# A change to a kernel

A Trainium2 kernel in raw Bass. Each change is traced through the code before it is run; then its result is given, and at the end why.

## The inputs

From the reference program:

~~~python
D_MODEL = 1024
BATCH = 1
SEQ = 256
DEPTH = 1
MEM_LEN = 256
NORM_EPS = 1e-6
SSD_HEAD_DIM = 64
SSD_HEADS = D_MODEL // SSD_HEAD_DIM
SSD_INNER = SSD_HEADS * SSD_HEAD_DIM
SSD_GROUPS = 4
SSD_HEADS_PER_GROUP = SSD_HEADS // SSD_GROUPS
SSD_STATE = 128
SSD_CONV = 4
SSD_CHUNK = 128
SSD_CONV_CH = SSD_INNER + 2 * SSD_GROUPS * SSD_STATE
FOX_HEAD_DIM = 128
FOX_HEADS = D_MODEL // FOX_HEAD_DIM
FOX_INNER = FOX_HEADS * FOX_HEAD_DIM
Q_BLOCK = 128
N_BRANCH = 2
IN_SPLITS = (SSD_INNER, SSD_CONV_CH, SSD_HEADS, FOX_INNER, FOX_INNER, FOX_INNER, FOX_HEADS, N_BRANCH * D_MODEL)
IN_COLS = sum(IN_SPLITS)
X_HEADS = 4
X_HEAD_DIM = D_MODEL // X_HEADS
N_EXPERTS = 32
TOP_K = 4
D_EXPERT = D_MODEL
SWIGLU_ALPHA = 1.702
SWIGLU_LIMIT = 7.0
EXPERT_BLOCK = 128
kernel_name = 'hybrid_ssd_fox_moe_layer'
~~~

The reference program's inputs, by name, type and shape:

~~~text
x: float32 [1, 256, 1024]
mem: float32 [1, 256, 1024]
norm_mix_g: float32 [1, 1024]
w_in: float32 [1, 1024, 8216]
conv_w: float32 [1, 4, 2048]
conv_b: float32 [1, 2048]
dt_bias: float32 [1, 16]
a_log: float32 [1, 16]
d_skip: float32 [1, 16]
ssd_norm_g: float32 [1, 1024]
w_ssd_branch: float32 [1, 1024, 1024]
b_forget: float32 [1, 8]
w_fox_branch: float32 [1, 1024, 1024]
b_gates: float32 [1, 2, 1024]
w_out: float32 [1, 1024, 1024]
norm_cross_g: float32 [1, 1024]
norm_mem_g: float32 [1, 1024]
w_cross_q: float32 [1, 1024, 1024]
w_cross_kv: float32 [1, 1024, 2048]
w_cross_o: float32 [1, 1024, 1024]
norm_ffn_g: float32 [1, 1024]
w_router: float32 [1, 1024, 32]
b_router: float32 [1, 32]
w_expert_in: float32 [1, 32, 1024, 2048]
b_expert_in: float32 [1, 32, 2048]
w_expert_out: float32 [1, 32, 1024, 1024]
b_expert_out: float32 [1, 32, 1024]
norm_final_g: float32 [1024]
~~~

## The kernel

This version passes the check below. Parts that the changes do not touch are left out, as marked.

~~~python
from contextlib import ExitStack
import numpy as np
import concourse.bass as bass
from concourse import mybir
D = 1024
S = 256
P = 128
KT = D // P
TB = S // P
SSD_H, SSD_P = 16, 64
SSD_G = 4
FOX_H = 8
X_H, X_D = 4, 256
NE, TOPK = 32, 4
DE = 1024
SLOTS = 64
MAX_EXTRA = S // SLOTS - 1
MAX_ITEMS = NE + TOPK * S // SLOTS
NI = 64
CHUNKS = 6
SLOTS_W = 10
ROUND = 5
EPS = 1e-6
LIMIT, ALPHA = 7.0, 1.702
NO_SLOT = 4096.0
MASKED = -1e30
FOX_SCALE = 128 ** -0.5
X_SCALE = X_D ** -0.5
C_Z, C_XBC, C_DT, C_Q, C_K, C_V, C_F, C_G = 0, 1024, 3072, 3088, 4112, 5136, 6160, 6168
def layer_program(nc, x, mem, norm_mix_g, w_in, conv_w, conv_b, dt_bias, a_log, d_skip, ssd_norm_g,
                  w_ssd, b_forget, w_fox, b_gates, w_out, norm_cross_g, norm_mem_g, w_cq, w_ckv, w_co,
                  norm_ffn_g, w_router, b_router, w_ein, b_ein, w_eout, b_eout, norm_final_g, out):
    f32, f32r, i32, u32 = mybir.dt.float32, mybir.dt.float32r, mybir.dt.int32, mybir.dt.uint32
    ALU = mybir.AluOpType
    ACT = mybir.ActivationFunctionType
    AX = mybir.AxisListType
    units = []
    def add(name, w, col0, *numbers):
        for n in numbers:
            units.append((name, n, w[:, col0 + 256 * n:col0 + 256 * (n + 1)]))
    win = w_in[0]
    add("xbc", win, C_XBC, *range(8))
    add("z", win, C_Z, *range(4))
    add("q", win, C_Q, *range(4))
    add("k", win, C_K, *range(4))
    add("v", win, C_V, *range(4))
    add("gate", win, C_G, *range(8))
    add("ssd", w_ssd[0], 0, *range(4))
    add("fox", w_fox[0], 0, *range(4))
    add("ck", w_ckv[0], 0, 0)
    add("out", w_out[0], 0, *range(4))
    add("ck", w_ckv[0], 0, 1, 2, 3)
# ... lines 53 to 55 left out
    NU = len(units)
    ON_ACT = {"xbc", "z", "q", "gate", "cq"}
    BY_TOKEN = {"v", "cv"}
    def unit(name, n):
        return next(u for u, (a, b, _) in enumerate(units) if (a, b) == (name, n))
    def drained(u):
        act = units[u][0] in ON_ACT
        return act, sum((units[v][0] in ON_ACT) == act for v in range(u + 1))
    SPLIT = {"u": 0, "yssd": 4, "mu": 8, "merged": 12, "u2": 16}
    SSD_FILL = {}
    for h_, n_ in zip((0, 1, 3, 4, 5, 7, 8, 9, 11, 12, 13, 15), range(12)):
        SSD_FILL[h_] = (("q", "k", "v")[n_ // 4], n_ % 4)
    FOX_FILL = {h_: ("gate", h_ + 1) for h_ in range(1, 7)} | {7: ("ssd", 0), 8: ("ssd", 1)}
    PJ = 3
    with ExitStack() as ctx:
        def sb(name, shape, dt=f32):
            return ctx.enter_context(nc.sbuf_tensor(name, shape, dt))
        def sem(name):
            return ctx.enter_context(nc.semaphore(name))
        PAGE = 2048
        arena = sb("arena", [P, 25 * PAGE])
        arena_at = nc.sbuf_base - 4 * 25 * PAGE
        def page(n, count=PAGE, at=0):
            return arena[:, n * PAGE + at:n * PAGE + at + count]
        def tiles(ap, n):
            return ap.rearrange("p (c t) -> p c t", c=n)
        def rounded(name, first, shape):
            return nc.alloc_sbuf_tensor_at(name, shape, f32r, offset=arena_at + 4 * PAGE * first)
        xin = tiles(page(0), TB)
        memin = tiles(page(1), TB)
        xb = tiles(page(2, 16 * 260), 16)
        cbm = tiles(page(4, 1536, 64), SSD_G)
        PT = page(4, 384, 64)
        xc = tiles(page(5, 2 * PAGE), 16)
        zs = tiles(page(8), KT)
        xdt = tiles(page(9), TB)
        qT, kT, V = tiles(page(0), KT), tiles(page(1), KT), tiles(page(7), TB)
        dm = [page(2, 384, 384 * j) for j in range(4)]
        ytmp = [page(3, 256, 256 * j) for j in range(2)]
        gate = tiles(page(2, 2 * PAGE), 16)
        merged = tiles(page(5), KT)
        mtmp = tiles(page(0), KT)
        ft = [page(4, 384, 448 + 384 * j) for j in range(2)]
        negc = page(4, 384, 1216)
        kxT, Vx, qx = tiles(page(6), KT), tiles(page(7), TB), tiles(page(20), KT)
        xp = [page(21, 512, 512 * j) for j in range(2)]
        xPT = page(21, 512, 1024)
        w_raw = nc.alloc_sbuf_tensor_at("w_raw", [P, 2, KT, 256], f32, offset=arena_at + 4 * PAGE * 14)
        raw_w = [w_raw[:, j, :, :] for j in range(2)]
        w_hi = rounded("w_hi", 12, [P, 4, KT, P])
        w_lo = rounded("w_lo", 10, [P, 4, KT, P])
        splits = {}
        for name, first in (("A", 16), ("B", 18), ("C", 8)):
            splits[name] = [rounded(f"{name}_{part}", first + j, [P, KT, S]) for j, part in enumerate(("hi", "lo"))]
        A_, B_, C_ = splits["A"], splits["B"], splits["C"]
        muT = tiles(page(20), KT)
        sq = tiles(page(21), KT)
        xtok = tiles(page(21), TB)
        hT = tiles(page(22), KT)
        uT = tiles(page(23), KT)
        def w_at(at, n):
            return page(12, n, at)
        xgs, xgT, glu, sig, lin, actT, ys = (w_at(512 * j, 512) for j in range(7))
        sgT, sg = w_at(3584, 256), w_at(3840, 256)
        outsb = tiles(page(1), TB)
        late = page(24)
        fmask = late[:, 0:384]
        c_g = late[:, 384:512]
        late_at = arena_at + 4 * 24 * PAGE
        acT = [nc.alloc_sbuf_tensor_at(f"acT_{part}", [24, S], f32r, offset=late_at + 4 * at)
               for part, at in (("hi", 512), ("lo", 1792))]
        dfT = late[0:24, 1536:1792]
        wdf = late[:, 768:960].rearrange("p (k n) -> p k n", k=KT)
        prow = late[:, 1024:1152]
        prow2 = late[0:16, 1152:1280]
        raw, sp, af = (tiles(late[:, at:at + 48], TB) for at in (1280, 1328, 1376))
        dt = tiles(late[:, 1424:1456], TB)
        alog, dall = late[:, 1456:1472], late[:, 1472:1488]
        dsk, bdf = late[:, 1488:1496], late[:, 1496:1520]
        W_AT = (0, 2, 4, 6, 8, 10, 23, 18, 14, 16)
        prow3 = late[0:4, 1536:1792]
        b1raw = sb("b1raw", [P, 2, 512])
        b1p = sb("b1p", [P, 2, 512], f32r)
        gfin = b1raw[:, :, :].rearrange("p a b -> p (a b)")
        halves = sb("halves", [P, P])
        selb = sb("selb", [P, P], f32r)
        pe1x = sb("pe1x", [P, NI])
        ident = sb("ident", [P, P])
        ident_r = sb("ident_r", [24, 24], f32r)
        tri = sb("tri", [P, 384])
        c_d = sb("c_d", [P, P])
        c_s = sb("c_s", [P, P])
        eps = sb("eps", [P, 1])
        prm = sb("prm", [P, 144])
        brt = sb("brt", [P, NE])
        wrt = sb("wrt", [P, KT, NE])
        actok = sb("actok", [P, TB, 24])
        st = sb("st", [P, TB])
        gst = sb("gst", [P, TB, SSD_G])
        mx = sb("mx", [P, 2, 2])
        warm = st[:, 0:1]
        rsum = sb("rsum", [P, 2, 2])
        rinv = sb("rinv", [P, 2, 2])
        iota = sb("iota", [P, 2, NI])
        iotai = sb("iotai", [P, 2, NI], i32)
        islot = sb("islot", [P, 2, NI])
        ifurther = sb("ifurther", [NE, 2, NI])
        fulls = sb("fulls", [NE, MAX_EXTRA])
        rowi = sb("rowi", [P, 1], i32)
        rowf = sb("rowf", [P, 1])
        table_at = iter(range(0, PAGE, 64))
        def table(n, rows=P):
            at = [next(table_at) for _ in range(n)][0]
            return page(20, 64 * n, at)[0:rows, :]
        def by_block(ap):
            return ap.rearrange("p (b n) -> p b n", b=TB)
        lg, em, msk, gt, posm = (by_block(table(1)) for _ in range(5))
        chosen_at = table(4)
        chosen = chosen_at.rearrange("p (b k e) -> p b k e", b=TB, k=TOPK)
        posT, lgT = chosen_at[0:NE, :], table(4, NE)
        pe2, pb2 = table(1, NE), table(1, NE)
        table(1)
        b2 = page(20, 16 * 64)
        gtT, pe1 = table(4, NE), table(1, NE)
        ipos = by_block(table(2))
        igate = by_block(table(2))
        sel = table(2)
        v8 = sb("v8", [P, TB, 8])
        i8 = sb("i8", [P, TB, 8], u32)
        i8f = sb("i8f", [P, TB, 8])
        smal = sb("smal", [P, TB, 4])
        ec = sb("ec", [NE, 8])
        meta = sb("meta", [1, NI + 1], i32)
        ps = ctx.enter_context(nc.psum_tensor("ps", [P, 8, 512], f32))
        CW, CB, G_MIX, G_CROSS, G_MEM, G_FFN, G_SSD, B_GATE = 0, 64, 80, 88, 96, 104, 112, 120
        ld_xs = [sem("ld_x0"), sem("ld_x1")]
        ld_mem, ld_prm, ld_small = sem("ld_mem"), sem("ld_prm"), sem("ld_small")
        w_loaded = [sem("w_loaded0"), sem("w_loaded1")]
        w_hi_ready, w_lo_ready = sem("w_hi_ready"), sem("w_lo_ready")
        w_done = sem("w_done")
        a_hi_ready, a_lo_ready = sem("a_hi_ready"), sem("a_lo_ready")
        act_drained, dve_drained = sem("act_drained"), sem("dve_drained")
        consts, ld_skip, dsk_ready = sem("consts"), sem("ld_skip"), sem("dsk_ready")
        pool_chain, dve_chain, act_chain = sem("pool_chain"), sem("dve_chain"), sem("act_chain")
        prm_psum, prm_ready = sem("prm_psum"), sem("prm_ready")
        tr_psum, tr_copied, tr_squared = sem("tr_psum"), sem("tr_copied"), sem("tr_squared")
        squared = sem("squared")
        sq_summed = sem("sq_summed")
        ms_psum, ms_root, st_ready, ms_rows, normed, normed_tiles = (sem("ms_psum"), sem("ms_root"), sem("st_ready"),
                                                       sem("ms_rows"), sem("normed"), sem("normed_tiles"))
        df_psum, df_raw, df_soft, df_ready = sem("df_psum"), sem("df_raw"), sem("df_soft"), sem("df_ready")
        cum_psum, cum_ready = sem("cum_psum"), sem("cum_ready")
        conv_begun, conved, xc_ready = sem("conv_begun"), sem("conved"), sem("xc_ready")
        dft_psum, dft_ready = sem("dft_psum"), sem("dft_ready")
        xdt_psum, xdt_ready = sem("xdt_psum"), sem("xdt_ready")
        cb_psum, cb_ready = sem("cb_psum"), sem("cb_ready")
        sb_psum, s_diff, s_exp, s_mt, sy_psum = (sem("sb_psum"), sem("s_diff"), sem("s_exp"),
                                                 sem("s_mt"), sem("sy_psum"))
        y_read, gated, gsq = sem("y_read"), sem("gated"), sem("gsq")
        gms_psum, g_root, gst_ready, g_rows, y_normed = (sem("gms_psum"), sem("g_root"), sem("gst_ready"),
# ... lines 216 to 236 left out
        ld_g = sem("ld_g")
        e_loaded = [sem(f"e_loaded{s}") for s in range(SLOTS_W)]
        e_used = sem("e_used")
        sel_ready, sg_ready, selb_ready = sem("sel_ready"), sem("sg_ready"), sem("selb_ready")
        h_psum, glu_ready, sig_ready, act_ready = (sem("h_psum"), sem("glu_ready"),
# ... lines 242 to 248 left out
        acc_done, f_sq, f_root, out_ready, stored = (sem("acc_done"), sem("f_sq"), sem("f_root"),
                                                     sem("out_ready"), sem("stored"))
        def e_chunk(expert, s):
            if s < 4:
                return w_ein[0, expert, 256 * s:256 * (s + 1), :].rearrange("(p c) n -> p (c n)", c=2)
            return w_eout[0, expert, 512 * (s - 4):512 * (s - 3), :].rearrange("(p c) n -> p (c n)", c=4)
        def e_slot(b):
            return page(W_AT[b], 2 * PAGE)
        block = ctx.enter_context(nc.Block())
        @block.sync
        def _(sp_):
# ... lines 260 to 262 left out
            def load(u):
                if u >= 2:
                    sp_.wait_ge(w_lo_ready, 2 * (u - 1))
                sp_.dma_start(raw_w[u % 2], units[u][2].rearrange("(k p) n -> p k n", p=P)).then_inc(w_loaded[u % 2], 16)
            def piece(n, h):
                cols = slice(PAGE * h, PAGE * (h + 1))
                sp_.dma_start(e_slot(n)[:, cols], e_chunk(n // CHUNKS, n % CHUNKS)[:, cols]).then_inc(e_loaded[n], 16)
            load(0)
            load(1)
# ... lines 272 to 278 left out
            sp_.dma_start(dall[:, :], d_skip[0].partition_broadcast(P)).then_inc(ld_skip, 16)
            sp_.dma_start(wrt[:, :, :], w_router[0].rearrange("(k p) n -> p k n", p=P)).then_inc(ld_small, 16)
            for u in range(2, unit("out", 3)):
                load(u)
                if u < 6:
                    rows = slice(32 * (u - 2), 32 * (u - 1))
                    sp_.dma_start(b1raw[rows, :, :], b_ein[0].rearrange("e (b h j) -> e b h j", b=2, h=2)[:, :, (u - 2) // 2, :]).then_inc(ld_b1, 16)
            sp_.wait_ge(a_lo_ready, SPLIT["merged"] + 4)
            ahead = [(0, 0), (0, 1), (1, 0), (1, 1), (2, 0), (2, 1), (6, 0), (6, 1)]
            for u in range(unit("out", 3), unit("cv", 1)):
                load(u)
                if ahead:
                    if ahead[0] == (6, 0):
                        sp_.wait_ge(a_lo_ready, SPLIT["u2"] + 4)
                    piece(*ahead.pop(0))
            load(unit("cv", 1))
            sp_.wait_ge(w_done, 2 * unit("cq", 3) + 2)
            piece(4, 0)
            load(unit("cv", 2))
            piece(4, 1)
            for u in range(unit("cv", 3), unit("co", 2)):
                load(u)
            sp_.wait_ge(xo_psum, X_H)
            load(unit("co", 2))
            piece(3, 0)
            load(unit("co", 3))
            piece(3, 1)
            for h in range(2):
                piece(7, h)
            sp_.wait_ge(w_lo_ready, 2 * NU)
            for h in range(2):
                piece(8, h)
            sp_.wait_ge(w_done, 2 * NU)
            for n in (5, 9):
                for h in range(2):
                    piece(n, h)
            sp_.wait_ge(item_psum, 2)
            sp_.dma_start(b2[0:NE, :], b_eout[0]).then_inc(ld_b2, 16)
            def refill(n, r):
                at = r + SLOTS_W
                sp_.wait_ge(e_used, n + 2)
                sp_.dma_start(e_slot(r % SLOTS_W), e_chunk(n_expert(n, r) + at // CHUNKS, at % CHUNKS)).then_inc(e_loaded[r % SLOTS_W], 16)
            def n_expert(n, r):
                return (n - r) // CHUNKS if isinstance(n, int) else ROUND * turn_
            sp_.wait_ge(b1_ready, 2)
            sp_.dma_start(gfin, norm_final_g.partition_broadcast(P)).then_inc(ld_g, 16)
            PER = CHUNKS * ROUND
            TURNS = (CHUNKS * NE - SLOTS_W) // PER
            with sp_.Fori(0, TURNS) as turn_:
                for r in range(PER):
                    refill(PER * turn_ + r, r)
            for r in range(CHUNKS * NE - SLOTS_W - PER * TURNS):
                refill(PER * TURNS + r, r)
            sp_.wait_ge(meta_ready, 1)
            n_items = sp_.value_load(meta[0:1, NI:NI + 1], min_val=NE, max_val=MAX_ITEMS)
            with sp_.If(n_items > NE):
                with sp_.Fori(NE, n_items) as i:
                    e = sp_.value_load(meta[0:1, bass.ds(i, 1)], min_val=0, max_val=NE - 1)
                    for s in range(CHUNKS):
                        sp_.wait_ge(e_used, CHUNKS * i + (s - 4))
                        sp_.dma_start(e_slot(s + 2), e_chunk(e, s)).then_inc(e_loaded[s + 2], 16)
            for tb in range(TB):
                for half in range(2):
                    cols = slice(512 * half, 512 * (half + 1))
                    sp_.wait_ge(out_ready, 2 * tb + half + 1)
                    sp_.dma_start(out[0, tb * P:(tb + 1) * P, cols], outsb[:, tb, cols]).then_inc(stored, 16)
            sp_.wait_ge(stored, 16 * 2 * TB)
        @block.gpsimd
        def _(pool):
            done = [0]
            def link(ins):
                done[0] += 1
                ins.then_inc(pool_chain, 1)
                pool.wait_ge(pool_chain, done[0])
            nc.gpsimd.memset(ident[:, :], 0.0).then_inc(pool_chain, 1)
            nc.gpsimd.memset(tri[:, :], 1.0).then_inc(pool_chain, 1)
            nc.gpsimd.memset(fmask[:, :], 0.0).then_inc(pool_chain, 1)
            done[0] = 3
            pool.wait_ge(pool_chain, 3)
            nc.gpsimd.affine_select(out=ident[:, :], in_=ident[:, :], compare_op=ALU.not_equal, fill=1.0,
                                    base=0, pattern=[[-1, P]], channel_multiplier=1).then_inc(consts, 1)
            nc.gpsimd.memset(c_d[:, :], 1.0 / D).then_inc(consts, 1)
            nc.gpsimd.memset(eps[:, :], EPS).then_inc(consts, 1)
            for at in (0, 256):
                nc.gpsimd.affine_select(out=tri[:, at:at + P], in_=tri[:, at:at + P], compare_op=ALU.is_ge,
                                        fill=0.0, base=0, pattern=[[1, P]], channel_multiplier=-1).then_inc(consts, 1)
                nc.gpsimd.affine_select(out=fmask[:, at:at + P], in_=fmask[:, at:at + P], compare_op=ALU.is_ge,
                                        fill=MASKED, base=0, pattern=[[-1, P]], channel_multiplier=1).then_inc(consts, 1)
            nc.gpsimd.memset(c_g[:, :], 1.0 / 256).then_inc(consts, 1)
            nc.gpsimd.memset(c_s[:, :], -float(SLOTS)).then_inc(consts, 1)
            link(nc.gpsimd.iota(iotai[:, :, :], pattern=[[0, 2], [1, NI]], base=0, channel_multiplier=0))
# ... lines 370 to 375 left out
            for h in range(2):
                rows = slice(64 * h, 64 * (h + 1))
                link(nc.gpsimd.memset(halves[rows, rows], 1.0))
            nc.gpsimd.tensor_scalar(islot[:, :, :], iota[:, :, :], -NO_SLOT, None, ALU.add).then_inc(pool_chain, 1)
            for b in range(2):
# ... lines 381 to 386 left out
            for j in range(2):
                rows = slice(64 * j, 64 * (j + 1))
                nc.gpsimd.tensor_copy(dsk[rows, :], dall[rows, j:SSD_H:2]).then_inc(dsk_ready, 1)
                pool.wait_ge(dsk_ready, j + 1)
            pool.wait_ge(ld_small, 16 * 7)
            pool.wait_ge(prm_ready, 1)
            nc.gpsimd.tensor_tensor(wrt[:, :, :], wrt[:, :, :],
                                    prm[:, G_FFN:G_FFN + KT].unsqueeze(2).to_broadcast([P, KT, NE]),
                                    ALU.mult).then_inc(wrt_ready, 1)
# ... lines 396 to 408 left out
        def _(pe):
            mm = nc.tensor.matmul
            idn = ident[:, :]
            def transposes(src, n):
                for j in range(4):
                    if n:
                        pe.wait_ge(tr_copied, 4 * (n - 1) + j + 1)
                    elif j % 2 == 0:
                        pe.wait_ge(ld_xs[j // 2], 16)
                    for c in (2 * j, 2 * j + 1):
                        for tb in range(TB):
                            at = (c % 2) * S + tb * P
                            last = nc.tensor.transpose(ps[:, 4 + j, at:at + P], src[:, tb, c * P:(c + 1) * P], idn)
                    last.then_inc(tr_psum, 1)
            def mean_squares(squares, count, summed=0):
                for c in range(KT):
                    if summed and 1 <= c <= 5:
                        continue
                    if summed and c == 0:
                        pe.wait_ge(sq_summed, summed)
                    elif c % 2 == 0:
                        pe.wait_ge(squares, count + c // 2 + 1)
                    for tb in range(TB):
                        last = mm(ps[:, 3, 508 + tb:509 + tb], sq[:, c, tb * P:(tb + 1) * P], c_d[:, 0:1],
                                  start=(c == 0 and tb == 0), stop=(c == KT - 1), skip_group_check=True)
                last.then_inc(ms_psum, 1)
            def inverse_rows(n):
                pe.wait_ge(st_ready, n + 1)
                for tb in range(TB):
                    last = mm(ps[:, 3, tb * P:(tb + 1) * P], st[:, tb:tb + 1].to_broadcast([P, P]), idn,
                              start=True, stop=True)
                last.then_inc(ms_rows, 1)
            def project(name, n, act, ready=None, between=None):
                u = unit(name, n)
                a_hi, a_lo = act
                if u >= PJ:
                    on_act, count = drained(u - PJ)
                    pe.wait_ge(act_drained if on_act else dve_drained, count)
                def tile_ready(k):
                    if ready and k % ready[2] == 0:
                        pe.wait_ge(ready[0], ready[1] + k // ready[2] + 1)
                for j in range(2):
                    o = ps[:, u % PJ, j * 256:(j + 1) * 256]
                    if name in BY_TOKEN:
                        pe.wait_ge(w_lo_ready, 2 * u + 2)
                        slots, rows = slice(2 * (u % 2), 2 * (u % 2) + 2), slice(j * P, (j + 1) * P)
                        for k in range(KT):
                            wh, wl = w_hi[:, slots, k, :], w_lo[:, slots, k, :]
                            mm(o, a_hi[:, k, rows], wh, start=(k == 0), stop=False)
                            mm(o, a_hi[:, k, rows], wl, start=False, stop=False)
                            last = mm(o, a_lo[:, k, rows], wh, start=False, stop=(k == KT - 1))
                    else:
                        pe.wait_ge(w_lo_ready, 2 * u + j + 1)
                        s = (2 * u + j) % 4
# ... lines 463 to 468 left out
                        if j == 0:
                            last.then_inc(w_done, 1)
                            if between:
                                between()
                last.then_inc(w_done, 2 if name in BY_TOKEN else 1)
            pe.wait_ge(consts, 2)
            transposes(xin, 0)
# ... lines 476 to 529 left out
            def running_sum(bank, r):
                row = ident_r[0:24, r:r + 1].to_broadcast([24, P])
                mm(ps[:, bank, 0:S], row, acT[0][:, :], start=True, stop=False)
                return mm(ps[:, bank, 0:S], row, acT[1][:, :], start=False, stop=True)
            for h in range(SSD_H + 2):
                if h < SSD_H:
                    if h < 2:
                        pe.wait_ge(cb_ready, h + 1)
                    else:
                        pe.wait_ge(s_diff, 2 * (h - 1))
                    running_sum(4 + h % 2, h).then_inc(sb_psum, 1)
                if h in SSD_FILL:
                    project(*SSD_FILL[h], A_)
                if h >= 3 and h % 2 == 1:
                    c = (h - 3) // 2
                    if c < 2:
                        pe.wait_ge(cb_ready, SSD_G)
                    else:
                        pe.wait_ge(y_read, c - 1)
                    for keys in range(TB):
                        for y in (2 * c, 2 * c + 1):
# ... lines 551 to 554 left out
                            if keys == 0:
                                mm(o[:, 0:S], x_y, dm[y % 4][:, 0:S], start=True, stop=False)
                            else:
                                mm(o[:, P:S], x_y, dm[y % 4][:, S:384], start=False, stop=True).then_inc(sy_psum, 1)
            def scores(h):
                if h >= 1:
                    pe.wait_ge(f_score, 4 * h)
                running_sum(4, SSD_H + h)
                mm(ps[:, 6 + h % 2, 0:P], qT[:, h, 0:P], kT[:, h, 0:P], start=True, stop=True)
                mm(ps[:, 6 + h % 2, P:384], qT[:, h, P:S], kT[:, h, :], start=True, stop=True).then_inc(f_psum, 1)
            pe.wait_ge(s_diff, 2 * SSD_H)
            pe.wait_ge(y_read, 7)
            on_act, count = drained(unit("k", 3))
            pe.wait_ge(dve_drained, count)
            pe.wait_ge(act_drained, drained(unit("q", 3))[1])
            scores(0)
# ... lines 571 to 588 left out
            for h in range(1, FOX_H + 1):
                if FOX_FILL[h][0] == "gate":
                    project(*FOX_FILL[h], A_)
                else:
                    project(*FOX_FILL[h], B_, (a_lo_ready, SPLIT["yssd"], 2))
                if h == 1:
# ... lines 595 to 658 left out
            def logits(n):
                for c in (2 * n, 2 * n + 1):
                    last = mm(ps[0:NE, 0, 0:S], wrt[:, c, :], hT[:, c, :], start=(c == 0), stop=(c == KT - 1))
                return last
            def by_token(c):
                for tb in range(TB):
                    last = mm(ps[:, 4 + 2 * tb + c // 4, (c % 4) * P:(c % 4 + 1) * P],
                              hT[:, c, tb * P:(tb + 1) * P], idn, start=(c % 4 == 0), stop=False,
                              skip_group_check=True)
                    if c % 4 == 3:
                        last.then_inc(tok_psum, 1)
            def pair(n):
                pe.wait_ge(dve_drained, drained(unit("co", n))[1])
                if n == 1:
                    pe.wait_ge(wrt_ready, 1)
                    logits(0)
                if n >= 1:
                    logits(n)
                by_token(2 * n)
                by_token(2 * n + 1)
# ... lines 679 to 694 left out
            def keep_clock(bank, n):
                for _ in range(n):
                    mm(ps[:, bank, 0:S], idn, tri[:, 0:S], start=True, stop=True)
# ... lines 698 to 729 left out
            def gather(i1):
                pe.wait_ge(sel_ready, 2 * i1)
                for tb in range(TB):
                    for half in range(2):
                        last = mm(ps[64 * half:64 * (half + 1), 2, :], sel[:, 64 * tb:64 * (tb + 1)],
                                  xtok[:, tb, 512 * half:512 * (half + 1)], start=(tb == 0), stop=(tb == TB - 1))
                last.then_inc(xg_psum, 1)
            def gathered_transposes(i1):
                pe.wait_ge(xg_copied, i1)
                for m in range(4):
                    at = 256 * (m // 2)
                    last = nc.tensor.transpose(ps[:, 2, m * P:(m + 1) * P], xgs[:, at + m % 2:at + 256:2], idn)
                last.then_inc(xgt_psum, 1)
            def scatter(each=None):
                for tb in range(TB):
                    for half in range(2):
                        rows = slice(64 * half, 64 * (half + 1))
                        last = mm(ps[:, 4 + 2 * tb + half, :], sgT[rows, tb * P:(tb + 1) * P], ys[rows, :],
                                  start=False, stop=bool(each), skip_group_check=True)
                    if each:
                        last.then_inc(each, 1)
                return last
            def bias(b):
                mm(ps[:, b, :], selb[:, :], b1p[:, b, :], start=True, stop=False, skip_group_check=True)
# ... lines 754 to 763 left out
            n_items = pe.value_load(meta[0:1, NI:NI + 1], min_val=NE, max_val=MAX_ITEMS)
            def item(i, slots, loads):
                pe.wait_ge(xgt_ready, i + 1)
                for s in range(4):
                    pe.wait_ge(e_loaded[slots[s]], loads[s])
                    w = e_slot(slots[s])
                    for c in range(2):
                        for b in range(2):
                            for half in range(2):
                                at = 2048 * c + b * DE + 512 * half
                                last = mm(ps[64 * half:64 * (half + 1), b, :], xg_cols[:, 2 * (s % 2) + c, s // 2, :],
                                          w[:, at:at + 512], start=False, stop=(s == 3 and c == 1), skip_group_check=True)
                    last.then_inc(h_psum if s == 3 else e_used, 2 if s == 0 else 1)
                pe.wait_ge(y_ready, i + 1)
                pe.wait_ge(sgt_ready, i + 1)
                scatter().then_inc(e_used, 1)
                gather(i + 2)
                pe.wait_ge(sg_ready, 2 * i + 2)
                for tb in range(TB):
                    last = nc.tensor.transpose(ps[:, 3, tb * P:(tb + 1) * P], sg[:, tb * P:(tb + 1) * P], idn)
                last.then_inc(sgt_psum, 1)
                pe.wait_ge(act_ready, i + 1)
                for m in range(4):
                    last = nc.tensor.transpose(ps[:, 0, m * P:(m + 1) * P], lin[:, m:512:4], idn)
                last.then_inc(at_psum, 1)
                gathered_transposes(i + 2)
                pe.wait_ge(selb_ready, i + 2)
                bias(1)
                pe.wait_ge(at_ready, i + 1)
                bias(0)
                pe.wait_ge(sgt_ready, i + 2)
                for s in range(4, 6):
                    pe.wait_ge(e_loaded[slots[s]], loads[s])
                    w = e_slot(slots[s])
                    for c in range(4):
                        for half in range(2):
                            at = D * c + 512 * half
                            last = mm(ps[64 * half:64 * (half + 1), 3, :], at_cols[:, c, s - 4, :], w[:, at:at + 512],
                                      start=(s == 4 and c == 0), stop=(s == 5 and c == 3))
                    last.then_inc(e_used if s < 5 else y_psum, 1)
            def turn(n, count):
                for j in range(count):
                    at = [CHUNKS * j + s for s in range(CHUNKS)]
                    item(ROUND * n + j, [a % SLOTS_W for a in at], [16 * (3 * n + (a // SLOTS_W + 2)) for a in at])
            FULL = NE // ROUND
            EARLY = FULL // 2
            with pe.Fori(0, EARLY) as n:
                turn(n, ROUND)
            pe.wait_ge(ld_b2, 16)
            for j in range(4):
                mm(ps[:, 4 + j, :], gtT[:, (j // 2) * P:(j // 2 + 1) * P], b2[0:NE, (j % 2) * 512:(j % 2 + 1) * 512],
                   start=False, stop=False, skip_group_check=True)
            with pe.Fori(EARLY, FULL) as n:
                turn(n, ROUND)
            turn(FULL, NE - ROUND * FULL)
            with pe.If(n_items > NE):
                with pe.Fori(NE, n_items) as i:
                    item(i, range(2, 2 + CHUNKS), [16 * i - 16 * (NE - 21)] * CHUNKS)
            pe.wait_ge(y_ready, n_items + 1)
            scatter(acc_done)
        @block.scalar
        def _(act):
            A = nc.scalar.activation
            done = [0]
            def link(ins):
                done[0] += 1
                ins.then_inc(act_chain, 1)
                act.wait_ge(act_chain, done[0])
            def squares(n, src):
                for tb in range(TB):
                    A(page(21, D, D * tb), src[:, tb, :], ACT.Square, accum_out=smal[:, tb, 2:3]).then_inc(tr_squared, 1)
            def root(n):
                act.wait_ge(*((tr_squared, 2 * n + 2) if n < 2 else (ms_psum, n - 1)))
                if n:
                    act.wait_ge(st_ready, n)
                    act.wait_ge(ms_rows, n)
                if n < 2:
                    A(st[:, :], smal[:, :, 2], ACT.Sqrt, scale=1.0 / D, bias=eps[:, :]).then_inc(ms_root, 1)
                else:
                    A(st[:, :], ps[:, 3, 508:508 + TB], ACT.Sqrt, bias=eps[:, :]).then_inc(ms_root, 1)
            def split_weights(u):
                if u == NU:
                    return
                act.wait_ge(w_loaded[u % 2], 16 * (u // 2 + 1))
                for j in range(2):
                    p = 2 * u + j
                    if p >= 4:
                        act.wait_ge(w_done, p - 3)
                    A(w_hi[:, p % 4, :, :], raw_w[u % 2][:, :, j * P:(j + 1) * P], ACT.Copy).then_inc(w_hi_ready, 1)
            def split_act(name, src, dst, ready, count, step):
                for j in range(4):
                    act.wait_ge(ready, count + step * (j + 1))
                    A(dst[0][:, 2 * j:2 * j + 2, :], src[:, 2 * j:2 * j + 2, :], ACT.Copy).then_inc(a_hi_ready, 1)
            def silu(n):
                for c in (2 * n, 2 * n + 1):
                    act.wait_ge(conved, c + 1)
                    A(xc[:, c, :], xc[:, c, :], ACT.Silu, bias=prm[:, CB + c:CB + c + 1]).then_inc(xc_ready, 1)
            def step(name, n):
                split_weights(unit(name, n) + 1)
                drain(name, n)
            def drain(name, n):
                u = unit(name, n)
                if name not in ON_ACT:
                    return
                act.wait_ge(w_done, 2 * u + 2)
                bank = ps[:, u % PJ, :]
# ... lines 870 to 876 left out
                elif name == "cq":
                    ins = A(qx[:, 2 * n:2 * n + 2, :], two, ACT.Copy, scale=X_SCALE)
                else:
                    for j in range(2):
                        c = 2 * n + j
# ... lines 882 to 939 left out
            def exps(h):
                act.wait_ge(f_score, 4 * h + 4)
                t = ft[h % 2]
                A(t[:, 0:P], t[:, 0:P], ACT.Exp, bias=mx[:, h % 2, 0:1], accum_out=rsum[:, h % 2, 0:1]).then_inc(f_exp, 1)
                A(t[:, P:384], t[:, P:384], ACT.Exp, bias=mx[:, h % 2, 1:2], accum_out=rsum[:, h % 2, 1:2]).then_inc(f_exp, 1)
# ... lines 945 to 950 left out
            def gate_sigmoid(branch):
                tiles_ = slice(8 * branch, 8 * branch + 8)
                A(gate[:, tiles_, :], gate[:, tiles_, :], ACT.Sigmoid).then_inc(gate_sig, 1)
# ... lines 954 to 985 left out
            def pair_square(name, n):
                act.wait_ge(dve_drained, drained(unit(name, n))[1])
                A(sq[:, 2 * n:2 * n + 2, :], hT[:, 2 * n:2 * n + 2, :], ACT.Square).then_inc(squared, 1)
# ... lines 989 to 1025 left out
            def tokens(tb):
                for half in range(2):
                    act.wait_ge(tok_psum, 2 * half + 2)
                    A(xtok[:, tb, 512 * half:512 * (half + 1)], ps[:, 4 + 2 * tb + half, :], ACT.Copy,
                      scale=st[:, tb:tb + 1]).then_inc(tok_ready, 1)
            act.wait_ge(st_ready, 4)
# ... lines 1032 to 1040 left out
            def gathered_copy(i1):
                act.wait_ge(xg_psum, i1)
                A(xgs, ps[:, 2, :], ACT.Copy).then_inc(xg_copied, 1)
            gathered_copy(1)
            act.wait_ge(meta_ready, 1)
            n_items = act.value_load(meta[0:1, NI:NI + 1], min_val=NE, max_val=MAX_ITEMS)
            with act.Fori(0, n_items) as i:
                act.wait_ge(glu_ready, i + 1)
                A(sig, glu, ACT.Sigmoid, scale=ALPHA).then_inc(sig_ready, 1)
# ... lines 1050 to 1064 left out
        def _(dve):
            V_ = nc.vector
            done = [0]
            def link(ins):
                done[0] += 1
                ins.then_inc(dve_chain, 1)
                dve.wait_ge(dve_chain, done[0])
            def inverse(n):
                dve.wait_ge(ms_root, n + 1)
                V_.reciprocal(st[:, :], st[:, :]).then_inc(st_ready, 1)
            def split_act(name, src, dst, j):
                dve.wait_ge(a_hi_ready, SPLIT[name] + j + 1)
                pair = slice(2 * j, 2 * j + 2)
                V_.tensor_tensor(dst[1][:, pair, :], src[:, pair, :], dst[0][:, pair, :].bitcast(f32),
                                 ALU.subtract).then_inc(a_lo_ready, 1)
# ... lines 1080 to 1095 left out
            def copies(n, dst):
                for j in range(4):
                    dve.wait_ge(tr_psum, 4 * n + j + 1)
                    V_.tensor_copy(dst[:, 2 * j:2 * j + 2, :].rearrange("p a b -> p (a b)"), ps[:, 4 + j, :]).then_inc(tr_copied, 1)
            def split_weights(u):
                if u == NU:
                    return
                for j in range(2):
                    p = 2 * u + j
                    dve.wait_ge(w_hi_ready, p + 1)
                    V_.tensor_tensor(w_lo[:, p % 4, :, :], raw_w[u % 2][:, :, j * P:(j + 1) * P],
                                     w_hi[:, p % 4, :, :].bitcast(f32), ALU.subtract).then_inc(w_lo_ready, 1)
            def step(name, n):
                split_weights(unit(name, n) + 1)
                drain(name, n)
            def drain(name, n):
                u = unit(name, n)
                if name in ON_ACT:
                    return
                dve.wait_ge(w_done, 2 * u + 2)
                bank = ps[:, u % PJ, :]
# ... lines 1117 to 1128 left out
                elif name == "fox":
                    link(V_.tensor_tensor(mtmp[:, pair, :], two, gate[:, 8 + 2 * n:10 + 2 * n, :], ALU.mult))
                    ins = V_.tensor_tensor(merged[:, pair, :], merged[:, pair, :], mtmp[:, pair, :], ALU.add)
                else:
                    ins = V_.tensor_tensor(hT[:, pair, :], hT[:, pair, :], two, ALU.add)
                ins.then_inc(dve_drained, 1)
# ... lines 1135 to 1147 left out
            def conv(n):
                pair = (2 * n, 2 * n + 1)
                for tap in range(1, 4):
                    for c in pair:
                        if tap == 1:
                            dve.wait_ge(conv_begun, c + 1)
                        else:
                            dve.wait_ge(dve_chain, done[0] - 1 if tap == 2 or c == pair[0] else done[0])
                        ins = V_.scalar_tensor_tensor(out=xc[:, c, :], in0=xb[:, c, 1 + tap:1 + tap + S],
                                                      scalar=prm[:, CW + 16 * tap + c:CW + 16 * tap + c + 1],
                                                      in1=xc[:, c, :], op0=ALU.mult, op1=ALU.add)
                        if tap < 3:
                            ins.then_inc(dve_chain, 1)
                            done[0] += 1
                        else:
                            ins.then_inc(conved, 1)
            for n in range(8):
# ... lines 1165 to 1167 left out
                if n == 0:
                    copies(1, muT)
                else:
                    conv(n - 1)
            step("z", 0)
# ... lines 1173 to 1244 left out
            def probabilities(h):
                t = ft[h % 2]
                dve.wait_ge(f_exp, 2 * h + 2)
                link(V_.reciprocal(rinv[:, h % 2, :], rsum[:, h % 2, :]))
                V_.tensor_scalar(t[:, 0:P], t[:, 0:P], rinv[:, h % 2, 0:1], None, ALU.mult).then_inc(f_norm, 1)
                V_.tensor_scalar(t[:, P:384], t[:, P:384], rinv[:, h % 2, 1:2], None, ALU.mult).then_inc(f_norm, 1)
# ... lines 1251 to 1294 left out
            for at in (32, 96):
                rows = slice(at, at + 32)
                V_.tensor_tensor(b1p[rows, :, :], b1raw[rows, :, :], b1p[rows, :, :].bitcast(f32), ALU.subtract).then_inc(b1_ready, 1)
            for n in range(4):
                step("out", n)
# ... lines 1300 to 1303 left out
            def norm_pair(j):
                for c in (2 * j, 2 * j + 1):
                    ins = V_.scalar_tensor_tensor(out=uT[:, c, :], in0=hT[:, c, :], scalar=prm[:, G_CROSS + c:G_CROSS + c + 1],
                                                  in1=ps[:, 3, 0:S], op0=ALU.mult, op1=ALU.mult)
                ins.then_inc(normed_tiles, 1)
# ... lines 1309 to 1350 left out
            for tb in range(TB):
                last = V_.max(v8[:, tb, :], lg[:, tb, :])
            link(last)
            V_.tensor_scalar(smal[:, :, 0], v8[:, :, 0], -1.0, None, ALU.mult).then_inc(top_ready, 1)
            for tb in range(TB):
                last = V_.max_index(i8[:, tb, :], v8[:, tb, :], lg[:, tb, :])
            link(last)
            link(V_.tensor_copy(i8f[:, :, :], i8[:, :, :]))
            for tb in range(TB):
                last = V_.tensor_tensor(chosen[:, tb, :, :], iota[:, 0, 0:NE].unsqueeze(1).to_broadcast([P, TOPK, NE]),
                                        i8f[:, tb, 0:TOPK].unsqueeze(2).to_broadcast([P, TOPK, NE]), ALU.is_equal)
            link(last)
            for tb in range(TB):
# ... lines 1364 to 1394 left out
            dve.wait_ge(item_psum, 1)
            V_.tensor_copy(ipos[:, :, :], ps[:, 0, 128:256].rearrange("p (a b) -> p a b", a=2)).then_inc(item_ready, 1)
            dve.wait_ge(item_ready, 1)
            dve.wait_ge(table_ready, 1)
            def selection(i, i1):
                for tb in range(TB):
                    V_.tensor_scalar(sel[:, 64 * tb:64 * (tb + 1)], islot[:, 0, :], ipos[:, tb, bass.ds(i, 1)], None,
                                     ALU.is_equal).then_inc(sel_ready, 1)
            def bias_row(i):
                V_.tensor_scalar(selb[:, :], halves[:, :], pe1x[:, bass.ds(i, 1)], None, ALU.mult).then_inc(selb_ready, 1)
            def gathered_columns(i1):
                dve.wait_ge(xgt_psum, i1)
                V_.tensor_tensor(xgT.rearrange("p (m a j) -> p m a j", m=4, a=2),
                                 ps[:, 2, :].rearrange("p (m a j) -> p m a j", m=4, a=2),
                                 prm[:, 136:144].rearrange("p (m a) -> p m a", m=4).unsqueeze(3).to_broadcast([P, 4, 2, SLOTS]),
                                 ALU.mult).then_inc(xgt_ready, 1)
# ... lines 1411 to 1415 left out
            dve.wait_ge(item_psum, 2)
            V_.tensor_copy(igate[:, :, :], ps[:, 1, 256:384].rearrange("p (a b) -> p a b", a=2)).then_inc(item_ready, 1)
            V_.tensor_copy(meta[0:1, 0:NI], ps[0:1, 1, 384:384 + NI]).then_inc(meta_ready, 1)
            dve.wait_ge(meta_ready, 1)
            gathered_columns(1)
            n_items = dve.value_load(meta[0:1, NI:NI + 1], min_val=NE, max_val=MAX_ITEMS)
            with dve.Fori(0, n_items) as i:
                dve.wait_ge(xg_psum, i + 1)
                selection(i + 1, i + 2)
                for tb in range(TB):
                    V_.tensor_scalar(sg[:, P * tb:P * (tb + 1)], islot[:, :, :].rearrange("p a b -> p (a b)"),
                                     ipos[:, tb, bass.ds(i, 1)], igate[:, tb, bass.ds(i, 1)],
                                     ALU.is_equal, ALU.mult).then_inc(sg_ready, 1)
                dve.wait_ge(h_psum, i + 1)
# ... lines 1430 to 1447 left out
INPUTS = ["x", "mem", "norm_mix_g", "w_in", "conv_w", "conv_b", "dt_bias", "a_log", "d_skip", "ssd_norm_g",
# ... lines 1449 to 1451 left out
def kernel(**inputs):
    import concourse.bacc as bacc
    from concourse.bass_utils import run_bass_kernel_spmd
    nc = bacc.Bacc("TRN2", target_bir_lowering=False, num_devices=1, dynamic_dma_scratch_size=1024)
    arrays, args = {}, []
    for name in INPUTS:
        a = np.ascontiguousarray(inputs[name])
        arrays[f"in_{name}"] = a
        args.append(nc.dram_tensor(f"in_{name}", a.shape, mybir.dt.from_np(a.dtype), kind="ExternalInput").ap())
    args.append(nc.dram_tensor("out_h", (1, S, D), mybir.dt.float32, kind="ExternalOutput").ap())
# ... lines 1462 to 1465 left out
~~~

## The check

Each version is built for the chip and then run in the instruction-level simulator with its race detector on. The run must end, and the outputs must be finite and agree with the reference within bounds. A version can fail by a data race, a semaphore race, a deadlock, NaN or inf, wrong values, a read of memory that it has not written, or a refusal by the build. The simulator fills memory that was never written with NaN and refuses most reads of bytes that still belong to an earlier tile.

## Change 1, to the kernel above

~~~diff
--- before.py
+++ after.py
@@ -18,8 +18,7 @@
 MAX_ITEMS = NE + TOPK * S // SLOTS
 NI = 64
 CHUNKS = 6
-SLOTS_W = 10
-ROUND = 5
+SLOTS_W = 11
 EPS = 1e-6
 LIMIT, ALPHA = 7.0, 1.702
 NO_SLOT = 4096.0
@@ -110,8 +109,8 @@
         A_, B_, C_ = splits["A"], splits["B"], splits["C"]
         muT = tiles(page(20), KT)
         sq = tiles(page(21), KT)
-        xtok = tiles(page(21), TB)
         hT = tiles(page(22), KT)
+        xtok = tiles(page(22), TB)
         uT = tiles(page(23), KT)
         def w_at(at, n):
             return page(12, n, at)
@@ -132,7 +131,7 @@
         dt = tiles(late[:, 1424:1456], TB)
         alog, dall = late[:, 1456:1472], late[:, 1472:1488]
         dsk, bdf = late[:, 1488:1496], late[:, 1496:1520]
-        W_AT = (0, 2, 4, 6, 8, 10, 23, 18, 14, 16)
+        W_AT = (0, 2, 4, 6, 8, 10, 23, 18, 14, 16, 20)
         prow3 = late[0:4, 1536:1792]
         b1raw = sb("b1raw", [P, 2, 512])
         b1p = sb("b1p", [P, 2, 512], f32r)
@@ -143,7 +142,7 @@
         ident = sb("ident", [P, P])
         ident_r = sb("ident_r", [24, 24], f32r)
         tri = sb("tri", [P, 384])
-        c_d = sb("c_d", [P, P])
+        c_d = sb("c_d", [P, 1])
         c_s = sb("c_s", [P, P])
         eps = sb("eps", [P, 1])
         prm = sb("prm", [P, 144])
@@ -163,10 +162,11 @@
         fulls = sb("fulls", [NE, MAX_EXTRA])
         rowi = sb("rowi", [P, 1], i32)
         rowf = sb("rowf", [P, 1])
-        table_at = iter(range(0, PAGE, 64))
+        tab = sb("tab", [P, 25 * 64])
+        table_at = iter(range(0, 25 * 64, 64))
         def table(n, rows=P):
             at = [next(table_at) for _ in range(n)][0]
-            return page(20, 64 * n, at)[0:rows, :]
+            return tab[0:rows, at:at + 64 * n]
         def by_block(ap):
             return ap.rearrange("p (b n) -> p b n", b=TB)
         lg, em, msk, gt, posm = (by_block(table(1)) for _ in range(5))
@@ -174,15 +174,13 @@
         chosen = chosen_at.rearrange("p (b k e) -> p b k e", b=TB, k=TOPK)
         posT, lgT = chosen_at[0:NE, :], table(4, NE)
         pe2, pb2 = table(1, NE), table(1, NE)
-        table(1)
-        b2 = page(20, 16 * 64)
+        v8, i8f = (tiles(ap, TB) for ap in (lambda t: (t[:, 0:16], t[:, 16:32]))(table(1)))
+        b2 = tab[:, 0:16 * 64]
         gtT, pe1 = table(4, NE), table(1, NE)
         ipos = by_block(table(2))
         igate = by_block(table(2))
-        sel = table(2)
-        v8 = sb("v8", [P, TB, 8])
+        sel = wrt[:, 0:4, :].rearrange("p k n -> p (k n)")
         i8 = sb("i8", [P, TB, 8], u32)
-        i8f = sb("i8f", [P, TB, 8])
         smal = sb("smal", [P, TB, 4])
         ec = sb("ec", [NE, 8])
         meta = sb("meta", [1, NI + 1], i32)
@@ -312,23 +310,17 @@
             for n in (5, 9):
                 for h in range(2):
                     piece(n, h)
+            sp_.wait_ge(ms_psum, 2)
+            for h in range(2):
+                piece(10, h)
             sp_.wait_ge(item_psum, 2)
             sp_.dma_start(b2[0:NE, :], b_eout[0]).then_inc(ld_b2, 16)
-            def refill(n, r):
-                at = r + SLOTS_W
-                sp_.wait_ge(e_used, n + 2)
-                sp_.dma_start(e_slot(r % SLOTS_W), e_chunk(n_expert(n, r) + at // CHUNKS, at % CHUNKS)).then_inc(e_loaded[r % SLOTS_W], 16)
-            def n_expert(n, r):
-                return (n - r) // CHUNKS if isinstance(n, int) else ROUND * turn_
             sp_.wait_ge(b1_ready, 2)
             sp_.dma_start(gfin, norm_final_g.partition_broadcast(P)).then_inc(ld_g, 16)
-            PER = CHUNKS * ROUND
-            TURNS = (CHUNKS * NE - SLOTS_W) // PER
-            with sp_.Fori(0, TURNS) as turn_:
-                for r in range(PER):
-                    refill(PER * turn_ + r, r)
-            for r in range(CHUNKS * NE - SLOTS_W - PER * TURNS):
-                refill(PER * TURNS + r, r)
+            for n in range(CHUNKS * NE - SLOTS_W):
+                at = n + SLOTS_W
+                sp_.wait_ge(e_used, n + 2)
+                sp_.dma_start(e_slot(at % SLOTS_W), e_chunk(at // CHUNKS, at % CHUNKS)).then_inc(e_loaded[at % SLOTS_W], 16)
             sp_.wait_ge(meta_ready, 1)
             n_items = sp_.value_load(meta[0:1, NI:NI + 1], min_val=NE, max_val=MAX_ITEMS)
             with sp_.If(n_items > NE):
@@ -336,7 +328,7 @@
                     e = sp_.value_load(meta[0:1, bass.ds(i, 1)], min_val=0, max_val=NE - 1)
                     for s in range(CHUNKS):
                         sp_.wait_ge(e_used, CHUNKS * i + (s - 4))
-                        sp_.dma_start(e_slot(s + 2), e_chunk(e, s)).then_inc(e_loaded[s + 2], 16)
+                        sp_.dma_start(e_slot(s + 5), e_chunk(e, s)).then_inc(e_loaded[s + 5], 16)
             for tb in range(TB):
                 for half in range(2):
                     cols = slice(512 * half, 512 * (half + 1))
@@ -801,24 +793,20 @@
                             last = mm(ps[64 * half:64 * (half + 1), 3, :], at_cols[:, c, s - 4, :], w[:, at:at + 512],
                                       start=(s == 4 and c == 0), stop=(s == 5 and c == 3))
                     last.then_inc(e_used if s < 5 else y_psum, 1)
-            def turn(n, count):
-                for j in range(count):
-                    at = [CHUNKS * j + s for s in range(CHUNKS)]
-                    item(ROUND * n + j, [a % SLOTS_W for a in at], [16 * (3 * n + (a // SLOTS_W + 2)) for a in at])
-            FULL = NE // ROUND
-            EARLY = FULL // 2
-            with pe.Fori(0, EARLY) as n:
-                turn(n, ROUND)
+            def expert(i):
+                at = [CHUNKS * i + s for s in range(CHUNKS)]
+                item(i, [a % SLOTS_W for a in at], [16 * (a // SLOTS_W + 2) for a in at])
+            for i in range(NE // 2):
+                expert(i)
             pe.wait_ge(ld_b2, 16)
             for j in range(4):
                 mm(ps[:, 4 + j, :], gtT[:, (j // 2) * P:(j // 2 + 1) * P], b2[0:NE, (j % 2) * 512:(j % 2 + 1) * 512],
                    start=False, stop=False, skip_group_check=True)
-            with pe.Fori(EARLY, FULL) as n:
-                turn(n, ROUND)
-            turn(FULL, NE - ROUND * FULL)
+            for i in range(NE // 2, NE):
+                expert(i)
             with pe.If(n_items > NE):
                 with pe.Fori(NE, n_items) as i:
-                    item(i, range(2, 2 + CHUNKS), [16 * i - 16 * (NE - 21)] * CHUNKS)
+                    item(i, range(5, 5 + CHUNKS), [16 * i - 16 * (NE - 19)] * CHUNKS)
             pe.wait_ge(y_ready, n_items + 1)
             scatter(acc_done)
         @block.scalar
~~~

### Trace

1. Diff by hunk.
- Constants: `SLOTS_W` 10 to 11, `ROUND` removed.
- `xtok` moves from page 21 to page 22, over `hT`.
- `W_AT` gains slot 10 at page 20 (pages 20-21).
- `c_d` shrinks to `[P, 1]`.
- `tab`, 25*64 floats, replaces page 20 for the tables.
- `v8` and `i8f` move into the formerly unused table, `b2` to `tab[:, 0:1024]`, `sel` into `wrt[:, 0:4, :]`.
- Sync: `piece(10, h)` behind `ms_psum` 2; refills unrolled; extra items load slots 5..10.
- Tensor: experts unrolled; extra items wait on slots 5..10 with constant 19; the b2 matmuls move from item 15 to item 16.

2. Space, in bytes per partition. Arena 25*8192 = 204800; b1raw and b1p 8192 (212992); halves and selb 1024 (214016); pe1x 256, ident 512, ident_r 96, tri 1536 (216416); c_d 4, c_s 512, eps 4 (216936); prm 576, brt 128, wrt 1024, actok 192 (218856); st 8, gst 32, mx, rsum and rinv 48 (218944); iota, iotai, islot, ifurther 2048 (220992); fulls 12, rowi 4, rowf 4 (221012); tab 6400 (227412); i8 64, smal 32, ec 32, meta 260 (227800). The active size is 229376, and the kernel asks for a scratch of 1024, leaving 228352. The Trainium skill's SBUF page gives a 16 KiB carveout as usual, but the earlier total of 222036 already exceeds what that would leave, so the 1024 setting governs. The margin is at most 552. Rounding each tensor to 32 bytes adds c_d 28, eps 28, st 24, three of 16 for 48, fulls 20, rowi 28, rowf 28, meta 28 = 232, total 228032. It still fits; a coarser rounding is not shown.

3. Does the table iterator run out? 5 + 4 + 4 + 1 + 1 + 1 + 4 + 1 + 2 + 2 = 25 entries from `range(0, 1600, 64)`. Exactly 25. Offsets: lg 0, chosen 320, lgT 576, pe2 832, pb2 896, v8/i8f 960, gtT 1024, pe1 1280, ipos 1344, igate 1472 to 1599. v8 is `t[:, 0:16]` as [P, 2, 8] and i8f is the next 16, the same shapes as before.

4. Does the b2 load overwrite live data? It covers 0..1023 and now includes v8 and i8f. It waits `item_psum` 2. Printed chain: `V_.max` fills v8, `max_index` and i8f feed `chosen`, and smal comes from v8; these feed positions and gates, which end in the item matmuls, the second giving `igate`. Some of the consumers are left out, yet a v8 or i8f value exists only to feed them. gtT at 1024, read by PE at mid-run, lies outside. No overlap with something live is shown.

5. `sel` in wrt. The last wrt reads are `logits(n)`, the very last being `logits(3)`. `selection` writes after router results derived from bank 0 of the logits, with `dve.wait_ge(item_psum, 1)` and `table_ready` printed ahead. The TensorE page says matmuls complete in program order, so a later PE increment covers the logits. The pool's scaling of wrt precedes via `wrt_ready`. Width 4*32 = 128 floats equals the two 64-column halves. Closed.

6. `xtok` over `hT`. xtok[:, 0, 0:512] is hT tiles 0,1; the second half is tiles 2,3; tb=1 gives 4,5 then 6,7. Could ACT write before PE reads? `tokens(0)` half 0 waits `tok_psum` 2, which is signalled after `by_token(3)`; tiles 0,1 were read by `by_token(0)`, `by_token(1)` and `logits(0)` before it. Half 1 waits 4, i.e. after `by_token(7)`, itself after `logits(3)`. Everything ACT does later in order, tb=1 included, is behind 4. `pair_square` reads hT on ACT earlier; `act.wait_ge(st_ready, 4)` follows `ms_psum` 2, which needed those squares. DVE's hT additions are covered by PE's `dve_drained` waits, in `pair` and ahead of `logits(3)`. Is hT needed later as residual? `by_token` puts it in banks 4..7 with `stop=False`, and `scatter` accumulates there. No printed reader remains.

7. Slot 10, pages 20-21. Former tenants: muT and qx on 20; sq, xp, xPT and the output of `squares` on 21. `root(n)` shows `ms_psum` 1 is norm 2 and 2 is norm 3, the FFN norm. The final matmul of that `mean_squares` reads sq tile 7 and increments; all sq writes were waited on through `squared` or `sq_summed`. Cross attention on qx and xp ended before the co outputs. xtok and the tables are gone from these pages. Slots 0..5 take pages 0-11, slot 6 takes 23-24, 7 takes 18-19, 8 takes 14-15, 9 takes 16-17, 10 takes 20-21; work stays on 12-13, xtok on 22. Disjoint.

8. Does the new `ms_psum` wait stop Sync from feeding something? All weight units are loaded and `w_done` 2*NU reached before it; the FFN norm needs no later DMA. The next wait, `item_psum` 2, comes later than the norm anyway. No cycle.

9. Refills. Chunk at = n+11 goes to slot at%11 = n%11, waiting `e_used` n+2. PE raises e_used per item: s=0 by 2, s=1 and s=2 by 1, scatter 1, s=4 by 1: 6 per item. Item 0: 2, 3, 4, 5 (covers chunk 3), 6, then item 1's first gives 8 (covers chunk 5, needing 7). Middle n=95 = 6*15+5 needs 97, reached at 98 in item 16. Last n=180 needs 182 = 6*30+2, chunk 180 itself. All safe. Progress: chunk 11 needs only chunk 0, so item 1's last chunk arrives.

10. Loaded counts. First loads are two pieces, 32 in all; wait for a=0..10 is 16*(0+2) = 32. a=11 waits 48 = 32+16. a=96: 96//11=8, wait 160; slot 8's ninth load gives 16*10 = 160. a=191: 17, wait 304; slot 4 has 18 loads, 16*19 = 304. The DMA page warns of two flights sharing a semaphore, but a slot's next load starts only after its chunk was used, and the pair is waited as a full total.

11. Extra items. Slots 5..10 hold chunks 181..186 last: 17 loads each, value 288. For i=32 the wait is 16*32 - 16*13 = 304 = 288+16. Each i adds one. Sync waits 192+s-4 = 188+s, so chunks up to 186+s are used, past 181+s. Item 31's chunks 187..191 sit in slots 0..4, untouched, and 186 in slot 10 is covered by s=5 at 193. For i=33 the wait 194+s is chunk 192+s plus 2, exact.

12. Unrolled PE. `item(i, ...)` takes ints in waits only. b2 matmuls after item 15 wait `ld_b2` 16; the b2 load needs only `item_psum` 2, ahead of refills, and accumulates with `start=False` into banks 4..7, commuting with scatters. `turn` carried no wait of its own; the removed loops held none other.

13. `c_d[:, 0:1]` is the printed reader, and the memset writes all of [P, 1]. Uses in left-out lines cannot be judged. The final-norm lines are left out too.

14. Weighing: counts, slots and reuse all close. The riskiest new access is ACT's `xtok` write over `hT`, closed by `act.wait_ge(tok_psum, 2 * half + 2)` in PE's order. The residual doubts are the margin of at most 552 bytes and unseen c_d or page 20/21 uses. The forecast is that the check is passed.

Verdict before the run: it passes the check (chance of passing: 80 in 100).

### Result

The version passed the check. It also gave the right result on a Trainium2 chip.

## Why change 1 passed

A near version failed with a data race:

~~~text
RaceCondition: Single-core race (core 0)
READ(arena) without proper synchronization with prior op WRITE(arena) which is DVE instruction #495, but this READ is only synchronized with DVE instructions through #494.
Prior Instruction I-8859 : DVE TensorScalarPtr out=[dt.float32@arena_set+49408:[[51200, 128], [1, 64]]] in=[dt.float32@islot_set:[[128, 128], [1, 64]], dt.float32@arena_set:R[DVE_tmp_8864][[51200, 128], [1, 1]]] op0=AluOpType.is_equal reverse0=False op1=AluOpType.bypass reverse1=False apply_transpose=False is_tensor_scalar_addr=False is_scalar_tensor_tensor=False is_tensor_tensor_scan=False negate_second_output=False  update:S[sel_ready]++1
[cut]
~~~

From that version to this one:

~~~diff
--- before.py
+++ after.py
@@ -143,5 +143,5 @@
         ident_r = sb("ident_r", [24, 24], f32r)
         tri = sb("tri", [P, 384])
-        c_d = sb("c_d", [P, P])
+        c_d = sb("c_d", [P, 1])
         c_s = sb("c_s", [P, P])
         eps = sb("eps", [P, 1])
@@ -163,6 +163,6 @@
         rowi = sb("rowi", [P, 1], i32)
         rowf = sb("rowf", [P, 1])
-        tab = sb("tab", [P, 21 * 64])
-        table_at = iter(range(0, 21 * 64, 64))
+        tab = sb("tab", [P, 25 * 64])
+        table_at = iter(range(0, 25 * 64, 64))
         def table(n, rows=P):
             at = [next(table_at) for _ in range(n)][0]
@@ -175,12 +175,11 @@
         posT, lgT = chosen_at[0:NE, :], table(4, NE)
         pe2, pb2 = table(1, NE), table(1, NE)
-        table(1)
+        v8, i8f = (tiles(ap, TB) for ap in (lambda t: (t[:, 0:16], t[:, 16:32]))(table(1)))
         b2 = tab[:, 0:16 * 64]
         gtT, pe1 = table(4, NE), table(1, NE)
-        ipos, igate = (by_block(late[:, at:at + 128]) for at in (0, 128))
-        sel = late[:, 256:384]
-        v8 = sb("v8", [P, TB, 8])
+        ipos = by_block(table(2))
+        igate = by_block(table(2))
+        sel = wrt[:, 0:4, :].rearrange("p k n -> p (k n)")
         i8 = sb("i8", [P, TB, 8], u32)
-        i8f = sb("i8f", [P, TB, 8])
         smal = sb("smal", [P, TB, 4])
         ec = sb("ec", [NE, 8])
~~~

Moving `xtok`, the tables and `sel` frees pages 20 and 21 for slot 10. The easiest place to break this is the new home of DVE's per-item tables, since every arena page except 12-13 and 22 now holds streamed expert weights.

`W_AT[6]` is 23, so `e_slot(6)` covers arena elements 47104 to 51199, which includes `late`. The near version had `sel = late[:, 256:384]`, with `ipos` and `igate` in `late[:, 0:256]`. The message's DVE write starts at 49408 = 24*2048 + 256, is 64 wide and updates `sel_ready`. That is the first half of `sel`, inside slot 6.

The reader is not printed. It is likely item's matmul over `w[:, at:at + 512]`, which waits `e_loaded`. `gather` waits `sel_ready` for 2 * i1, which covers both writes. A further wait would not save the data, because `sel` overwrites weights.

This version keeps it right with `sel = wrt[:, 0:4, :]...` and `ipos = by_block(table(2))`, both outside the arena. `wrt` is last read by `logits(3)`, before the item results that DVE awaits. `gather` waits `sel_ready`, and DVE waits `xg_psum` before rewriting `sel`. The rule that a read must be ordered after a prior write of the same bytes comes from the message; the overlap comes from the code.

The trace in hindsight. The forecast was right. Steps 3, 5 and 7 decided it together: tables inside `tab`, `sel` in the finished `wrt`, and slot 6 taking pages 23-24. Step 14 named `xtok` as riskiest; the near run points to `sel`, which step 5 had closed.

The recount agrees: 227800 bytes, 25 table entries, 182 for the last refill, 288 then 304 for the extra items.

Step 4 (consumers of `v8` and `i8f`), step 7 (end of cross attention on pages 20-21) and step 13 (`c_d` readers) rested partly on left-out lines. The result settles these for the checked inputs, and it settles that the space fits; the exact rounding and the margin of at most 552 bytes stay unmeasured.

To carry over. When a change packs small work tables into memory that also serves weight slots, list each slot's full page range, including its second page, and check that no table written during the weight loop lies inside one. A retired buffer outside the arena is safe from its old use once its earlier reads and writes are ordered before the new writes.
